# A change to a kernel

A Trainium2 kernel in Tile. Each change is traced through the code before it is run; then its result is given, and at the end why.

## The inputs

From the reference program:

~~~python
D_MODEL = 1024
BATCH = 1
SEQ = 512
DEPTH = 1
GRID_W = 64
CTX_LEN = 256
EPS = 1e-6
N_MOD = 6
SSD_HEADS = 16
SSD_HEAD_DIM = 64
SSD_INNER = SSD_HEADS * SSD_HEAD_DIM
SSD_GROUPS = 2
SSD_REP = SSD_HEADS // SSD_GROUPS
SSD_STATE = 128
SSD_CONV = 5
SSD_CHUNK = 128
SSD_XBC = SSD_INNER + 2 * SSD_GROUPS * SSD_STATE
CONV_DIM = 768
CONV_WIDTH = 31
POOL_DIM = 768
POOL_WINDOWS = (2, 4, 8, 16)
POOL_GROUPS = len(POOL_WINDOWS)
POOL_GROUP_DIM = POOL_DIM // POOL_GROUPS
POOL_OUT_DIM = D_MODEL // POOL_GROUPS
N_BRANCH = 3
FFN_HIDDEN = -(-(8 * D_MODEL) // (3 * 256)) * 256
IN_WIDTHS = (SSD_INNER, SSD_XBC, 2 * SSD_HEADS, 2 * CONV_DIM, POOL_DIM, N_BRANCH * D_MODEL)
IN_DIM = sum(IN_WIDTHS)
SPLIT_POINTS = tuple(int(v) for v in np.cumsum(IN_WIDTHS)[:-1])
kernel_name = 'hybrid_ssd_conformer_pool_dit_block'
_first_inputs = setup_inputs
~~~

The reference program's inputs, by name, type and shape:

~~~text
x: float32 [1, 512, 1024]
c: float32 [1, 1024]
ctx: float32 [1, 256, 1024]
c_ctx: float32 [1024]
w_ada: float32 [1, 1024, 6144]
b_ada: float32 [1, 6144]
norm1_g: float32 [1, 1024]
norm2_g: float32 [1, 1024]
w_in: float32 [1, 1024, 7968]
ssd_conv_w: float32 [1, 5, 1536]
ssd_conv_b: float32 [1, 1536]
ssd_a_log: float32 [1, 2, 16]
ssd_dt_bias: float32 [1, 2, 16]
ssd_d: float32 [1, 16]
ssd_norm_g: float32 [1, 1024]
ssd_w_out: float32 [1, 1024, 1024]
cv_dw_w: float32 [1, 31, 768]
cv_dw_b: float32 [1, 768]
cv_ln_g: float32 [1, 768]
cv_ln_b: float32 [1, 768]
cv_w_out: float32 [1, 768, 1024]
pool_w: float32 [1, 4, 192, 256]
pool_scale: float32 [1, 1024]
w_out: float32 [1, 1024, 1024]
ffn_w_gate: float32 [1, 1024, 2816]
ffn_w_up: float32 [1, 1024, 2816]
ffn_w_down: float32 [1, 2816, 1024]
final_g: float32 [1024]
~~~

## The kernel

This version passes the check below.

~~~python
from collections import deque
from contextlib import ExitStack
import concourse.bass as bass
import concourse.tile as tile
from concourse import mybir
from concourse._compat import with_exitstack
F32 = mybir.dt.float32
F32R = mybir.dt.float32r
AF = mybir.ActivationFunctionType
ALU = mybir.AluOpType
P = 128
T = 512
TC = 256
KT = 8
EPS = 1e-6
NFF = 22
VEC_FIELDS = [
    ("b_ada", 48),
    ("norm1_g", 8),
    ("norm2_g", 8),
    ("final_g", 8),
    ("conv_b", 12),
    ("conv_w", 60),
    ("dw_b", 6),
    ("dw_w", 186),
    ("ln_g", 6),
    ("ln_b", 6),
    ("pool_s", 8),
    ("ssd_g", 8),
    ("rowmask", 4),
]
VEC_OFF = {}
_o = 0
for _n, _w in VEC_FIELDS:
    VEC_OFF[_n] = _o
    _o += _w
NVEC = _o
@with_exitstack
def hybrid_block(ctx, tc, x, cx, cck, cc, wad0, wada, vec, prm, cst, inv, onehot, win, wdt, wcv, wpl, wso, wout, wgu, wdn, out):
    nc = tc.nc
    V = nc.vector
    S = nc.scalar
    PE = nc.tensor
    per = ctx.enter_context(tc.tile_pool(name="per", bufs=1))
    psum = ctx.enter_context(tc.tile_pool(name="psum", bufs=1, space=bass.MemoryType.PSUM))
    dram = ctx.enter_context(tc.tile_pool(name="dram", bufs=1, space=bass.MemoryType.DRAM))
    uid = [0]
    def nm(s):
        uid[0] += 1
        return f"{s}_{uid[0]}"
    def pt(pool, shape, tag, bufs, dt=F32):
        return pool.tile(shape, dt, tag=tag, name=nm(tag), bufs=bufs)
    def mmp():
        return pt(psum, [P, T], "mm", 3)
    def psp():
        return pt(psum, [P, T], "ps", 4)
    def tmp():
        return pt(per, [P, T], "tmp", 4)
    def ldt():
        return pt(per, [P, T], "ld", 3)
    vec_t = per.tile([P, NVEC], F32, tag="vec", name="vec_t")
    nc.scalar.dma_start(vec_t, vec)
    def vc(field, i, n=1):
        o = VEC_OFF[field] + i
        return vec_t[:, o : o + n]
    cst_t = per.tile([P, 5, P], F32, tag="cst", name="cst_t")
    ident, u_inc, l_inc, s_gt, s_lt = (cst_t[:, i, :] for i in range(5))
    inv_t = per.tile([P, 6, 8], F32, tag="inv", name="inv_t")
    prm_t = per.tile([P, 80], F32, tag="prm", name="prm_t")
    ones_t = {}
    for key, val in (("1024", 1.0 / 1024), ("768", 1.0 / 768), ("512", 1.0 / 512), ("1", 1.0)):
        ones_t[key] = per.tile([P, P], F32, tag="ones" + key, name="ones" + key)
        V.memset(ones_t[key], val)
    eps_t = per.tile([P, 1], F32, tag="eps", name="eps_t")
    V.memset(eps_t, EPS)
    mod_l = per.tile([P, 48], F32, tag="modl", name="mod_l")
    mod_c = per.tile([P, 16], F32, tag="modc", name="mod_c")
    m1_l = per.tile([P, 8], F32, tag="m1l", name="m1_l")
    m1_c = per.tile([P, 8], F32, tag="m1c", name="m1_c")
    m2_l = per.tile([P, 8], F32, tag="m2l", name="m2_l")
    neg = per.tile([P, 22], F32, tag="neg", name="neg")
    lng_n, ssg_n, fin_n = neg[:, 0:6], neg[:, 6:14], neg[:, 14:22]
    def load_raw(src, n):
        raw = pt(per, [P, 1024], "wr", 3)
        nc.sync.dma_start(raw[:, :n], src)
        return raw
    def load_unit(src, n=1024):
        with tc.high_priority():
            raw = load_raw(src, n)
            hi = pt(per, [P, 1024], "whi", 3, F32R)
            lo = pt(per, [P, 1024], "wlo", 3, F32R)
            S.copy(hi[:, :n], raw[:, :n])
            V.tensor_tensor(lo[:, :n], raw[:, :n], hi[:, :n], ALU.subtract)
        return hi, lo
    def split(dst_hi, dst_lo, src):
        S.copy(dst_hi, src)
        V.tensor_tensor(dst_lo, src, dst_hi, ALU.subtract)
    def mm3(o, w, col, rhs, first, last):
        hi, lo = w
        rh, rl = rhs
        PE.matmul(o, hi[:, col : col + P], rh, start=first, stop=False)
        PE.matmul(o, hi[:, col : col + P], rl, start=False, stop=False)
        PE.matmul(o, lo[:, col : col + P], rh, start=False, stop=last)
    def rnorm(ms, n, r):
        y0 = tmp()[:, :n]
        S.activation(y0, ms, AF.Abs_reciprocal_sqrt, bias=eps_t)
        a = tmp()[:, :n]
        V.tensor_tensor(a, y0, y0, ALU.mult)
        V.scalar_tensor_tensor(a, ms, EPS, a, ALU.add, ALU.mult)
        V.scalar_tensor_tensor(r, a, 3.0, y0, ALU.subtract, ALU.mult)
    def ada(idx, sil, dst, di, src):
        raw = load_raw(src, 1024)
        V.tensor_tensor_reduce(
            raw, raw, sil, 1.0, vc("b_ada", idx), ALU.mult, ALU.add, dst[:, di : di + 1]
        )
    def mod_scale(dst, t, scale_col, g_col):
        V.scalar_tensor_tensor(dst[:, t : t + 1], scale_col, 1.0, g_col, ALU.add, ALU.mult)
        V.tensor_scalar(dst[:, t : t + 1], dst[:, t : t + 1], -0.5, None, ALU.mult)
    def sq_acc(acc, src, first, n):
        if first:
            S.activation(acc[:, :n], src, AF.Square)
        else:
            q = tmp()[:, :n]
            S.activation(q, src, AF.Square)
            V.tensor_tensor(acc[:, :n], acc[:, :n], q, ALU.add)
    ph1 = ExitStack()
    f1 = ph1.enter_context(tc.tile_pool(name="f1", bufs=1))
    def slot_a():
        return pt(f1, [P, 4, T], "A", 2)
    def slot_b(dt=F32R):
        return pt(f1, [P, T], "B", 12, dt)
    def slot_h(shape):
        return pt(f1, shape, "H", 2)
    def slot_v(shape=None, dt=F32):
        return pt(f1, shape or [P, T], "V", 6, dt)
    def slot_x(shape):
        return pt(per, shape, "X", 1)
    hh = []
    for t in range(KT):
        hh.append((pt(per, [P, T], "hh", 8, F32R), pt(per, [P, T], "hl", 8, F32R)))
    nc.scalar.dma_start(cst_t, cst)
    cct = per.tile([P, KT, 2], F32, tag="cct", name="cct")
    nc.scalar.dma_start(cct, cck)
    xs = []
    for t in range(KT):
        xt = slot_b(F32)
        nc.scalar.dma_start(xt, x[:, t, :])
        xs.append(xt)
    S.activation(cct, cct, AF.Silu)
    nc.scalar.dma_start(inv_t, inv)
    nc.scalar.dma_start(prm_t, prm)
    V.tensor_scalar(lng_n, vc("ln_g", 0, 6), -0.5, None, ALU.mult)
    V.tensor_scalar(ssg_n, vc("ssd_g", 0, 8), -0.5, None, ALU.mult)
    V.tensor_scalar(fin_n, vc("final_g", 0, 8), -0.5, None, ALU.mult)
    def norm_sum(tiles, n):
        acc = pt(per, [P, T], "sum", 1)
        for t, xt in enumerate(tiles):
            sq_acc(acc, xt, t == 0, n)
        ms = psp()[:, :n]
        PE.matmul(ms, ones_t["1024"], acc[:, :n], start=True, stop=True)
        r = acc[:, :n]
        rnorm(ms, n, r)
        return r
    def make_h(xt, r, n, m1, s1, hi, lo):
        u = tmp()[:, :n]
        V.tensor_tensor(u, xt, r, ALU.mult)
        f = tmp()[:, :n]
        S.activation(f, u, AF.Identity, bias=s1, scale=m1)
        split(hi, lo, f)
    def ada_block(blk):
        o = psp()[0:2, :]
        for hf in range(2):
            raw = slot_a() if hf == 0 else slot_h([P, 4, T])
            nc.sync.dma_start(raw, wad0[blk, :, 4 * hf : 4 * hf + 4, :])
            for k in range(4):
                PE.matmul(o, cct[:, 4 * hf + k, :], raw[:, k, :], start=hf + k == 0, stop=hf + k == 4)
        sb = tmp()[0:2, :]
        S.copy(sb, o)
        tp = psp()
        for q in range(4):
            PE.transpose(tp[:, 2 * q : 2 * q + 2], sb[:, q * P : (q + 1) * P], ident[0:2, 0:2])
        t3 = tp[:, 0:8].rearrange("p (q c) -> p q c", c=2)
        bi = blk * 4
        V.tensor_tensor(mod_l[:, bi : bi + 4], t3[:, :, 0], vc("b_ada", bi, 4), ALU.add)
        V.tensor_tensor(mod_c[:, bi : bi + 4], t3[:, :, 1], vc("b_ada", bi, 4), ALU.add)
    r = norm_sum(xs, T)
    for half in range(2):
        ada_block(2 + half)
        ada_block(half)
        hs = slice(4 * half, 4 * half + 4)
        ss = slice(8 + 4 * half, 12 + 4 * half)
        for m1, mod in ((m1_l, mod_l), (m1_c, mod_c)):
            V.scalar_tensor_tensor(m1[:, hs], mod[:, ss], 1.0, vc("norm1_g", 4 * half, 4), ALU.add, ALU.mult)
            V.tensor_scalar(m1[:, hs], m1[:, hs], -0.5, None, ALU.mult)
        for t in range(4 * half, 4 * half + 4):
            make_h(xs[t], r, T, m1_l[:, t : t + 1], mod_l[:, t : t + 1], *hh[t])
    bg = deque()
    def add_bg(name, gen):
        bg.append((name, gen))
    def pump(us):
        while us > 0 and bg:
            try:
                us -= next(bg[0][1])
            except StopIteration:
                bg.popleft()
    def need(name):
        while any(b[0] == name for b in bg):
            pump(0.1)
    def win_tile(i):
        w = load_unit(win[i])
        o = mmp()
        for k in range(KT):
            mm3(o, w, k * P, hh[k], k == 0, k == KT - 1)
        return o
    acc_cv = [slot_a(), slot_a()]
    def acv(j):
        return acc_cv[j // 3][:, j % 3, :]
    def conv31(j, pad):
        accs = [acv(2 * j + e).rearrange("p (r w) -> p r w", w=64) for e in range(2)]
        for e in range(2):
            i = 2 * j + e
            S.activation(
                accs[e], pad[:, e, :, 0:64], AF.Identity, bias=vc("dw_b", i), scale=vc("dw_w", i * 31)
            )
        for k in range(1, 31):
            for e in range(2):
                i = 2 * j + e
                V.scalar_tensor_tensor(
                    accs[e], pad[:, e, :, k : k + 64], vc("dw_w", i * 31 + k), accs[e], ALU.mult, ALU.add
                )
            yield 1.33
    def ln_gen(res):
        mu = psp()
        for j in range(6):
            PE.matmul(mu, ones_t["768"], acv(j), start=j == 0, stop=j == 5)
        acc = pt(per, [P, T], "sum", 1)
        for j in range(6):
            V.tensor_tensor(acv(j), acv(j), mu, ALU.subtract)
            sq_acc(acc, acv(j), j == 0, T)
            yield 1.2
        var = psp()
        PE.matmul(var, ones_t["768"], acc, start=True, stop=True)
        r = acc
        rnorm(var, T, r)
        yield 1.9
        for j in range(6):
            V.tensor_tensor(acv(j), acv(j), r, ALU.mult)
            S.activation(acv(j), acv(j), AF.Silu, bias=vc("ln_b", j), scale=lng_n[:, j : j + 1])
            hi, lo = slot_b(), slot_b()
            split(hi, lo, acv(j))
            res.append((hi, lo))
            yield 1.2
    iw = 0
    for j in range(3):
        pad = slot_h([P, 2, 8, 94])
        nc.gpsimd.memset(pad[:, :, :, 0:15], 0.0)
        nc.gpsimd.memset(pad[:, :, :, 79:94], 0.0)
        for e in range(2):
            ob = win_tile(iw)
            sg = tmp()
            S.activation(sg, ob, AF.Sigmoid)
            pump(3.5)
            oa = win_tile(iw + 1)
            iw += 2
            V.tensor_tensor(
                pad[:, e, :, 15:79],
                oa.rearrange("p (r w) -> p r w", w=64),
                sg.rearrange("p (r w) -> p r w", w=64),
                ALU.mult,
            )
            pump(3.0)
        add_bg("conv31", conv31(j, pad))
    cvy = []
    add_bg("ln", ln_gen(cvy))
    def pool_tile(i, o, res):
        pad = pt(per, [P, 1024], "wr", 3).rearrange("p (r w) -> p r w", w=64)
        nc.gpsimd.memset(pad[:, 0:4, :], 0.0)
        nc.gpsimd.memset(pad[:, 12:16, :], 0.0)
        u = o.rearrange("p (r w) -> p r w", w=64)
        S.copy(pad[:, 4:12, :], u)
        dst = tmp()
        d3 = dst.rearrange("p (r w) -> p r w", w=64)
        def shift_add(r0, r1, d):
            V.tensor_tensor(pad[:, r0:r1, :], pad[:, r0:r1, :], pad[:, r0 + d : r1 + d, :], ALU.add)
        def put(sl, src):
            n = sl.stop - sl.start
            V.tensor_tensor(d3[sl], src, inv_t[sl, i, :].unsqueeze(2).to_broadcast([n, 8, 64]), ALU.mult)
        full, low, high = slice(0, P), slice(0, 64), slice(64, P)
        if i == 0:
            shift_add(3, 11, 1)
            put(full, pad[:, 3:11, :])
        elif i == 1:
            shift_add(2, 12, 1)
            put(low, pad[low, 3:11, :])
            shift_add(2, 10, 2)
            put(high, pad[high, 2:10, :])
        elif i == 2:
            shift_add(2, 12, 1)
            shift_add(2, 10, 2)
            put(full, pad[:, 2:10, :])
        elif i == 5:
            shift_add(4, 8, 4)
            shift_add(4, 6, 2)
            shift_add(4, 5, 1)
            put(full, pad[:, 4:5, :].to_broadcast([P, 8, 64]))
        else:
            shift_add(0, 14, 1)
            shift_add(0, 12, 2)
            shift_add(0, 8, 4)
            if i == 3:
                put(full, pad[:, 0:8, :])
            else:
                put(low, pad[low, 0:8, :])
                put(high, pad[high, 4:5, :].to_broadcast([64, 8, 64]))
        V.tensor_tensor(d3, d3, u, ALU.subtract)
        hi, lo = slot_b(), slot_b()
        split(hi, lo, dst)
        res.append((hi, lo))
    mrg = dram.tile([P, KT, T], F32, name="mrg")
    g0d = dram.tile([P, KT, T], F32, name="g0d")
    ltd = dram.tile([2, P, T], F32, name="ltd")
    hc = []
    def ctx_gen():
        xc = slot_x([P, KT, TC])
        nc.sync.dma_start(xc, cx)
        xs_c = [xc[:, t, :] for t in range(KT)]
        r = norm_sum(xs_c, TC)
        yield 6.0
        for t in range(KT):
            h = pt(f1, [P, 2, TC], "B", 12, F32R)
            make_h(xs_c[t], r, TC, m1_c[:, t : t + 1], mod_c[:, t : t + 1], h[:, 0, :], h[:, 1, :])
            hc.append((h[:, 0, :], h[:, 1, :]))
            yield 1.3
    plp = []
    for half in range(2):
        for i in range(3 * half, 3 * half + 3):
            o = win_tile(iw)
            iw += 1
            pool_tile(i, o, plp)
            pump(0.5)
        if half == 0:
            add_bg("ctx", ctx_gen())
            bg.rotate(1)
        pw = load_unit(wpl[half])
        for m in range(4 * half, 4 * half + 4):
            o = win_tile(iw)
            iw += 1
            sg = tmp()
            S.activation(sg, o, AF.Sigmoid)
            g = m // 2
            oy = mmp()
            for q, kt in enumerate(((0, 1), (1, 2), (3, 4), (4, 5))[g]):
                col = ((g % 2) * 2 + q) * 256 + (m % 2) * P
                mm3(oy, pw, col, plp[kt], q == 0, q == 1)
            gp = tmp()
            V.scalar_tensor_tensor(gp, oy, vc("pool_s", m), sg, ALU.mult, ALU.mult)
            nc.sync.dma_start(mrg[:, m, :], gp)
            pump(4.0)
    need("ctx")
    w = load_unit(wdt)
    o = mmp()
    oc = psp()
    for k in range(KT):
        mm3(o, w, k * P, hh[k], k == 0, k == KT - 1)
    for k in range(KT):
        mm3(oc[:, :TC], w, k * P, hc[k], k == 0, k == KT - 1)
    dts = f1.tile([P, 6, 32], F32, tag="dts", name="dts")
    dte = f1.tile([P, 14, 32], F32, tag="dte", name="dte")
    wdec = f1.tile([P, 6, 32], F32, tag="wdec", name="wdec")
    dta = f1.tile([P, 6, 32], F32, tag="dta", name="dta")
    ea = f1.tile([P, 32], F32, tag="ea", name="ea")
    lt = [f1.tile([P, T], F32R, tag=f"lt{d}", name=f"lt{d}") for d in range(2)]
    rt = f1.tile([P, T], F32R, tag="rt", name="rt")
    rs = f1.tile([P, T], F32, tag="rs", name="rs")
    nc.sync.dma_start(rs, onehot)
    dtr = tmp()
    S.copy(dtr[0:32, :], o[0:32, :])
    dtrc = tmp()
    S.copy(dtrc[0:32, :TC], oc[0:32, :TC])
    pst = psp()
    for z in range(6):
        src = dtr[0:32, z * P : (z + 1) * P] if z < 4 else dtrc[0:32, (z - 4) * P : (z - 3) * P]
        PE.transpose(pst[:, z * 32 : (z + 1) * 32], src, ident[0:32, 0:32])
    def dt_gen():
        n = 192
        v = slot_v()[:, :n]
        V.tensor_tensor(
            v.rearrange("p (z c) -> p z c", c=32),
            pst[:, :n].rearrange("p (z c) -> p z c", c=32),
            prm_t[:, 0:32].unsqueeze(1).to_broadcast([P, 6, 32]),
            ALU.add,
        )
        e = slot_v()[:, :n]
        S.activation(e, v, AF.Abs)
        S.activation(e, e, AF.Exp, scale=-1.0)
        q = slot_v()[:, :n]
        V.tensor_scalar(q, e, 2.0, None, ALU.add)
        V.reciprocal(q, q)
        V.tensor_tensor(e, e, q, ALU.mult)
        yield 2.5
        t2 = slot_v()[:, :n]
        V.tensor_tensor(t2, e, e, ALU.mult)
        V.tensor_scalar(q, t2, 1.0 / 19, None, ALU.mult)
        for c in (17, 15, 13, 11, 9, 7, 5, 3):
            V.scalar_tensor_tensor(q, q, 1.0 / c, t2, ALU.add, ALU.mult)
        V.scalar_tensor_tensor(q, q, 1.0, e, ALU.add, ALU.mult)
        V.tensor_scalar(v, v, 0.0, None, ALU.max)
        dflat = dts.rearrange("p z c -> p (z c)")
        V.scalar_tensor_tensor(dflat, q, 2.0, v, ALU.mult, ALU.add)
        yield 4.0
        S.activation(ea, prm_t[:, 32:64], AF.Exp)
        a = dta
        V.scalar_tensor_tensor(a, dts, -1.0, ea.unsqueeze(1).to_broadcast([P, 6, 32]), ALU.mult, ALU.mult)
        pc = psp()
        p3 = pc[:, :448].rearrange("p (z c) -> p z c", c=32)
        for d, (inc, st) in enumerate(((u_inc, s_gt), (l_inc, s_lt))):
            hs = slice(16 * d, 16 * d + 16)
            PE.matmul(p3[:, 0:4, hs], inc, a[:, 0:4, hs], start=True, stop=True)
            PE.matmul(p3[:, 4:8, hs], st, a[:, 0:4, hs], start=True, stop=True)
            far = 0 if d == 0 else 1
            near = 1 - far
            PE.matmul(p3[:, 8 + near, hs], st, a[:, 4 + near, hs], start=True, stop=True)
            PE.matmul(p3[:, 8 + far, hs], st, a[:, 4 + far, hs], start=True, stop=False)
            PE.matmul(p3[:, 8 + far, hs], ones_t["1"], a[:, 4 + near, hs], start=False, stop=True)
        PE.matmul(p3[:, 10:14, :], ones_t["1"], a[:, 0:4, :], start=True, stop=True)
        S.activation(dte.rearrange("p z c -> p (z c)"), pc[:, :448], AF.Exp)
        V.tensor_tensor(wdec, dts, dte[:, 4:10, :], ALU.mult)
        yield 1.0
        for d, inc in enumerate((u_inc, l_inc)):
            ap = slot_v([P, 4, P])
            V.memset(ap, 0.0)
            a5 = a[:, 0:4, 16 * d : 16 * d + 16].rearrange("p z (u j) -> p z u j", j=4)
            ap5 = ap.rearrange("p z (u j) -> p z u j", j=32)
            for z in range(4):
                V.tensor_copy(ap5[:, z, :, 0:4], a5[:, z])
                V.tensor_copy(ap5[:, z, :, 4:8], a5[:, z])
            pl = psp()
            for z in range(4):
                PE.matmul(pl[:, z * P : (z + 1) * P], ap[:, z, :], inc, start=True, stop=True)
            hi = slot_v(dt=F32R)
            lo = slot_v(dt=F32R)
            S.copy(hi, pl)
            V.tensor_tensor(lo, pl, hi, ALU.subtract)
            hm = tmp()
            S.activation(hm, hi, AF.Identity, bias=vc("rowmask", 2 + d), scale=vc("rowmask", 0))
            V.scalar_tensor_tensor(lt[d], lo, vc("rowmask", 1), hm, ALU.mult, ALU.add)
            nc.sync.dma_start(ltd[d], lt[d].bitcast(F32))
            yield 4.0
    for _ in dt_gen():
        pass
    bt = f1.tile([P, 2, T], F32, tag="bt", name="bt")
    ct = f1.tile([P, 2, T], F32, tag="ct", name="ct")
    btok = f1.tile([P, 4, 2, P], F32, tag="btok", name="btok")
    btokc = f1.tile([P, 2, 2, P], F32, tag="btokc", name="btokc")
    state = {}
    def conv5(i, pads, dsts):
        accs = []
        for pad, n in pads:
            a = slot_v()[:, :n] if n == T else state["cacc"]
            S.activation(a, pad[:, 0:n], AF.Identity, bias=vc("conv_b", i), scale=vc("conv_w", i * 5))
            accs.append(a)
        for k in range(1, 5):
            for (pad, n), a in zip(pads, accs):
                V.scalar_tensor_tensor(a, pad[:, k : k + n], vc("conv_w", i * 5 + k), a, ALU.mult, ALU.add)
            yield 1.1
        for (pad, n), a, d in zip(pads, accs, dsts):
            S.activation(d if d is not None else a, a, AF.Silu)
        return_vals = accs
        state["acc", i] = return_vals
    def xbc_gen(i, pads):
        if i in (8, 9):
            g = i - 8
            yield from conv5(i, pads, [bt[:, g, :], None])
            bc = state.pop(("acc", i))[1]
            tp = psp()
            for z in range(4):
                PE.transpose(tp[:, z * P : (z + 1) * P], bt[:, g, z * P : (z + 1) * P], ident)
            S.copy(btok[:, :, g, :], tp.rearrange("p (z n) -> p z n", n=P))
            tp = psp()
            for z in range(2):
                PE.transpose(tp[:, z * P : (z + 1) * P], bc[:, z * P : (z + 1) * P], ident)
            S.copy(btokc[:, :, g, :], tp[:, :TC].rearrange("p (z n) -> p z n", n=P))
            yield 0.2
        elif i >= 10:
            yield from conv5(i, pads, [ct[:, i - 10, :]])
        else:
            yield from conv5(i, pads, [None, None])
            a, ac = state.pop(("acc", i))
            tp = psp()
            for z in range(4):
                PE.transpose(tp[:, z * P : (z + 1) * P], a[:, z * P : (z + 1) * P], ident)
            S.copy(state["xtok"][:, :, i * P : (i + 1) * P], tp.rearrange("p (z n) -> p z n", n=P))
            tpc = psp()
            for z in range(2):
                PE.transpose(tpc[:, z * P : (z + 1) * P], ac[:, z * P : (z + 1) * P], ident)
            xw = slot_v([P, 2, 2, P])
            for d in range(2):
                V.tensor_tensor(
                    xw[:, d, :, :].rearrange("p z (h c) -> p z h c", c=64),
                    tpc[:, :TC].rearrange("p (z h c) -> p z h c", h=2, c=64),
                    wdec[:, 4:6, 16 * d + 2 * i : 16 * d + 2 * i + 2].unsqueeze(3).to_broadcast([P, 2, 2, 64]),
                    ALU.mult,
                )
            st = psp()
            for d in range(2):
                for z in range(2):
                    PE.matmul(
                        st[:, d * P : (d + 1) * P], btokc[:, z, i // 4, :], xw[:, d, z, :], start=z == 0, stop=z == 1
                    )
            S.copy(state["pinit"][:, :, i * P : (i + 1) * P], st[:, :TC].rearrange("p (d n) -> p d n", n=P))
            yield 1.0
    state["xtok"] = slot_x([P, 4, 1024])
    state["pinit"] = None
    for i in (8, 9, 10, 11, 0, 1, 2, 3, 4, 5, 6, 7):
        lat = i >= 10
        w = load_unit(win[iw])
        iw += 1
        o = mmp()
        for k in range(KT):
            mm3(o, w, k * P, hh[k], k == 0, k == KT - 1)
        pad = slot_v([P, 516])
        V.memset(pad[:, 0:2], 0.0)
        V.memset(pad[:, 514:516], 0.0)
        S.copy(pad[:, 2:514], o)
        pads = [(pad, T)]
        if not lat:
            oc = psp()
            for k in range(KT):
                mm3(oc[:, :TC], w, k * P, hc[k], k == 0, k == KT - 1)
            padc = slot_v([P, 516])
            state["cacc"] = padc[:, 260:516]
            padc = padc[:, 0:260]
            V.memset(padc[:, 0:2], 0.0)
            V.memset(padc[:, 258:260], 0.0)
            S.copy(padc[:, 2:258], oc[:, :TC])
            pads.append((padc, TC))
        if state["pinit"] is None and i == 0:
            need("conv31")
            state["pinit"] = slot_h([P, 2, 1024])
        for _ in xbc_gen(i, pads):
            pass
        pump(1.0)
    need("ln")
    sz = [None, None]
    def z_tile(g, t):
        if sz[g] is None:
            sz[g] = slot_a()
        i = z0 + g * 4 + t
        o = win_tile(i)
        S.activation(sz[g][:, t, :], o, AF.Silu)
    def g0_tile(m):
        o = win_tile(g00 + m)
        sg = tmp()
        S.activation(sg, o, AF.Sigmoid)
        nc.sync.dma_start(g0d[:, m, :], sg)
    def g1_tile(m):
        mr = ldt()
        nc.sync.dma_start(mr, mrg[:, m, :])
        o = win_tile(g10 + m)
        sg = tmp()
        S.activation(sg, o, AF.Sigmoid)
        w = load_unit(wcv[m], 768)
        oy = mmp()
        for k in range(6):
            mm3(oy, w, k * P, cvy[k], k == 0, k == 5)
        V.tensor_tensor(sg, oy, sg, ALU.mult)
        V.tensor_tensor(mr, sg, mr, ALU.add)
        nc.sync.dma_start(mrg[:, m, :], mr)
    g10 = iw
    z0 = iw + 8
    g00 = iw + 16
    y_hl = []
    def ssd_gen(g):
        xtok = state["xtok"]
        pinit = state["pinit"]
        gs = slice(g * 512, (g + 1) * 512)
        prun = slot_h([P, 4, 512])
        def h3(ap):
            return ap.rearrange("p (h c) -> p h c", c=64)
        def bc(ap):
            return ap.unsqueeze(2).to_broadcast([P, 8, 64])
        def heads(d):
            return slice(16 * d + 8 * g, 16 * d + 8 * g + 8)
        def step(d, z, src, dst):
            xw = slot_v()
            V.tensor_tensor(h3(xw), h3(xtok[:, z, gs]), bc(wdec[:, z, heads(d)]), ALU.mult)
            sp = psp()
            PE.matmul(sp, btok[:, z, g, :], xw, start=True, stop=True)
            V.tensor_tensor(h3(dst), h3(src), bc(dte[:, 10 + z, heads(d)]), ALU.mult)
            V.tensor_tensor(dst, dst, sp, ALU.add)
        pb = {3: pinit[:, 1, gs]}
        for z in (3, 2, 1):
            pb[z - 1] = prun[:, z - 1, :]
            step(1, z, pb[z], pb[z - 1])
            yield 1.9
        pf = pinit[:, 0, gs]
        for z in range(4):
            zs = slice(z * P, (z + 1) * P)
            cb = psp()
            PE.matmul(cb[:, :P], bt[:, g, zs], ct[:, g, zs], start=True, stop=True)
            cbm = pt(f1, [P, 2, P], "cbm", 2)
            V.tensor_tensor(cbm[:, 0, :], cb[:, :P], u_inc, ALU.mult)
            V.tensor_tensor(cbm[:, 1, :], cb[:, :P], l_inc, ALU.mult)
            v = slot_v()
            yo = psp()
            PE.matmul(yo, ct[:, g, zs], pf, start=True, stop=True)
            V.tensor_tensor(h3(v), h3(yo), bc(dte[:, z, heads(0)]), ALU.mult)
            v2 = slot_v()
            yo = psp()
            PE.matmul(yo, ct[:, g, zs], pb[z], start=True, stop=True)
            V.tensor_tensor(h3(v2), h3(yo), bc(dte[:, z, heads(1)]), ALU.mult)
            V.tensor_tensor(v, v, v2, ALU.add)
            yield 2.2
            xd = slot_v()
            for h in range(8):
                S.activation(
                    xd[:, h * 64 : (h + 1) * 64],
                    xtok[:, z, g * 512 + h * 64 : g * 512 + (h + 1) * 64],
                    AF.Identity,
                    scale=prm_t[:, 64 + 8 * g + h : 65 + 8 * g + h],
                )
            V.tensor_tensor(v, v, xd, ALU.add)
            if z < 3:
                dst = prun[:, 3, :] if z % 2 == 0 else pinit[:, 0, gs]
                step(0, z, pf, dst)
                pf = dst
            yield 2.5
            for d in range(2):
                for uu in (2 * g, 2 * g + 1):
                    r0 = 32 * uu + 8 + 2 * d
                    nc.sync.dma_start(
                        rs[r0 : r0 + 2, :].rearrange("i (j l) -> i j l", l=P),
                        ltd[d, 32 * uu : 32 * uu + 8, zs].rearrange("(i j) l -> i j l", i=2),
                    )
            hs = slice(64 * g, 64 * g + 64)
            S.copy(rt[hs, :], rs[hs, :])
            y = pt(psum, [P, 4, P], "y", 1)
            for u in range(2):
                uu = 2 * g + u
                pd = []
                for d in range(2):
                    rows = slice(32 * uu, 32 * uu + 32)
                    dp = psp()
                    PE.matmul(dp, lt[d][rows, zs], rt[rows, :], start=True, stop=True)
                    pd.append(dp)
                eb = slot_v()
                S.copy(eb, pd[1])
                V.tensor_tensor(eb, pd[0], eb, ALU.min)
                S.activation(eb, eb, AF.Exp)
                gt = slot_v()
                for j in range(4):
                    h = 8 * g + 4 * u + j
                    js = slice(j * P, (j + 1) * P)
                    S.activation(gt[:, js], cbm[:, 1, :], AF.Identity, scale=dts[:, z, 16 + h : 17 + h])
                    V.scalar_tensor_tensor(
                        gt[:, js], cbm[:, 0, :], dts[:, z, h : h + 1], gt[:, js], ALU.mult, ALU.add
                    )
                V.tensor_tensor(gt, gt, eb, ALU.mult)
                for j in range(4):
                    hg = 4 * u + j
                    ps = slice(64 * (hg % 2), 64 * (hg % 2) + 64)
                    cs = slice(hg * 64, hg * 64 + 64)
                    PE.matmul(y[ps, hg // 2, :], v[:, cs], ident, start=True, stop=False)
                    PE.matmul(
                        y[ps, hg // 2, :],
                        xtok[:, z, g * 512 + hg * 64 : g * 512 + hg * 64 + 64],
                        gt[:, j * P : (j + 1) * P],
                        start=False,
                        stop=True,
                    )
                yield 2.4
            yz = sz[g][:, :, zs]
            V.tensor_tensor(yz, y, yz, ALU.mult)
            sq = slot_v([P, 4, P])
            S.activation(sq, yz, AF.Square)
            V.tensor_tensor(sq[:, 0:2, :], sq[:, 0:2, :], sq[:, 2:4, :], ALU.add)
            ms = psp()
            PE.matmul(ms[:, :P], ones_t["512"], sq[:, 0, :], start=True, stop=False)
            PE.matmul(ms[:, :P], ones_t["512"], sq[:, 1, :], start=False, stop=True)
            r = pt(f1, [P, P], "r128", 1)
            rnorm(ms[:, :P], P, r)
            V.tensor_tensor(yz, yz, r.unsqueeze(1).to_broadcast([P, 4, P]), ALU.mult)
            yield 2.4
        for t in range(4):
            hi, lo = pt(per, [P, T], "hh", 8, F32R), pt(per, [P, T], "hl", 8, F32R)
            f = sz[g][:, t, :]
            S.activation(f, f, AF.Identity, scale=ssg_n[:, 4 * g + t : 4 * g + t + 1])
            split(hi, lo, f)
            y_hl.append((hi, lo))
        yield 2.4
    for t in range(4):
        z_tile(0, t)
    add_bg("ssd0", ssd_gen(0))
    for m in range(8):
        g1_tile(m)
        pump(5.0)
    for t in range(4):
        z_tile(1, t)
        pump(4.0)
    need("ssd0")
    add_bg("ssd1", ssd_gen(1))
    for m in range(8):
        g0_tile(m)
        pump(5.0)
    need("ssd1")
    sil2 = slot_h([P, 1024])
    nc.sync.dma_start(sil2, cc[0:1, :].to_broadcast([P, 1024]))
    S.activation(sil2, sil2, AF.Silu)
    mg = []
    for m in range(8):
        mr, g0 = ldt(), ldt()
        nc.sync.dma_start(mr, mrg[:, m, :])
        nc.sync.dma_start(g0, g0d[:, m, :])
        w = load_unit(wso[m])
        o = mmp()
        for k in range(KT):
            mm3(o, w, k * P, y_hl[k], k == 0, k == KT - 1)
        V.tensor_tensor(g0, o, g0, ALU.mult)
        V.tensor_tensor(mr, g0, mr, ALU.add)
        if m < 6:
            hi, lo = slot_b(), slot_b()
        else:
            a = pt(f1, [P, 4, T], "A", 2, F32R)
            hi, lo = a[:, 0, :], a[:, 1, :]
        split(hi, lo, mr)
        mg.append((hi, lo))
        ada(16 + m, sil2, mod_l, 16 + m, wada[m])
        ada(32 + m, sil2, mod_l, 32 + m, wada[16 + m])
    x1 = slot_x([P, KT, T])
    acc = pt(per, [P, T], "sum", 1)
    for m in range(8):
        xr = ldt()
        nc.sync.dma_start(xr, x[:, m, :])
        w = load_unit(wout[m])
        o = mmp()
        for k in range(KT):
            mm3(o, w, k * P, mg[k], k == 0, k == KT - 1)
        V.scalar_tensor_tensor(x1[:, m, :], o, mod_l[:, 16 + m : 17 + m], xr, ALU.mult, ALU.add)
        sq_acc(acc, x1[:, m, :], m == 0, T)
        ada(24 + m, sil2, mod_l, 24 + m, wada[8 + m])
        mod_scale(m2_l, m, mod_l[:, 32 + m : 33 + m], vc("norm2_g", m))
        if m >= 4:
            for q in (2 * m, 2 * m + 1):
                ada(32 + q, sil2, mod_l, 32 + q, wada[16 + q])
    ph1.close()
    ms = psp()
    PE.matmul(ms, ones_t["1024"], acc, start=True, stop=True)
    r = acc
    rnorm(ms, T, r)
    f2 = ctx.enter_context(tc.tile_pool(name="f2", bufs=1))
    h2 = []
    for t in range(KT):
        hi, lo = pt(per, [P, T], "hh", 8, F32R), pt(per, [P, T], "hl", 8, F32R)
        make_h(x1[:, t, :], r, T, m2_l[:, t : t + 1], mod_l[:, 24 + t : 25 + t], hi, lo)
        h2.append((hi, lo))
    hid = []
    for i in range(NFF):
        wg = load_unit(wgu[i, :, 0:1024])
        og = mmp()
        for k in range(KT):
            mm3(og, wg, k * P, h2[k], k == 0, k == KT - 1)
        sg = tmp()
        S.activation(sg, og, AF.Silu)
        wu = load_unit(wgu[i, :, 1024:2048])
        ou = mmp()
        for k in range(KT):
            mm3(ou, wu, k * P, h2[k], k == 0, k == KT - 1)
        V.tensor_tensor(sg, ou, sg, ALU.mult)
        hi, lo = pt(f2, [P, T], "fh", NFF, F32R), pt(f2, [P, T], "fl", NFF, F32R)
        split(hi, lo, sg)
        hid.append((hi, lo))
    acc = pt(per, [P, T], "sum", 1)
    for m in range(8):
        o = mmp()
        for k0, kn in ((0, 8), (8, 8), (16, 6)):
            w = load_unit(wdn[m, :, k0 * P : (k0 + kn) * P], kn * P)
            for k in range(kn):
                mm3(o, w, k * P, hid[k0 + k], k0 + k == 0, k0 + k == NFF - 1)
        V.scalar_tensor_tensor(x1[:, m, :], o, mod_l[:, 40 + m : 41 + m], x1[:, m, :], ALU.mult, ALU.add)
        sq_acc(acc, x1[:, m, :], m == 0, T)
    ms = psp()
    PE.matmul(ms, ones_t["1024"], acc, start=True, stop=True)
    r = acc
    rnorm(ms, T, r)
    for t in range(KT):
        ot = tmp()
        V.scalar_tensor_tensor(ot, x1[:, t, :], fin_n[:, t : t + 1], r, ALU.mult, ALU.mult)
        nc.sync.dma_start(out[:, t, :], ot)
def _layout(inputs):
    import numpy as np
    f = {k: np.asarray(v) for k, v in inputs.items()}
    def ch(v):
        v = np.asarray(v).reshape(-1, P)
        return v.T
    def act(a):
        return np.ascontiguousarray(a.T.reshape(-1, P, a.shape[0]).transpose(1, 0, 2))
    def tiles(w):
        k, n = w.shape
        t = w.reshape(k // P, P, n // P, P).transpose(2, 1, 0, 3)
        return np.ascontiguousarray(t.reshape(n // P, P, k))
    d = {}
    d["x"] = act(f["x"][0])
    d["cx"] = act(f["ctx"][0])
    d["cck"] = np.ascontiguousarray(np.stack([f["c"][0], f["c_ctx"]], axis=1).reshape(KT, P, 2).transpose(1, 0, 2))
    d["wad0"] = np.ascontiguousarray(f["w_ada"][0][:, :2048].reshape(KT, P, 4, T).transpose(2, 1, 0, 3))
    d["cc"] = np.ascontiguousarray(f["c"].reshape(1, 1024))
    d["wada"] = np.ascontiguousarray(f["w_ada"][0][:, 2048:].T.reshape(32, P, 1024))
    k = np.arange(P)
    rowmask = np.zeros((P, 4), np.float32)
    rowmask[:, 0] = (k % 32) < 4
    rowmask[:, 1] = ((k % 32) >= 4) & ((k % 32) < 8)
    rowmask[:, 2] = ((k % 32) >= 8) & ((k % 32) < 10)
    rowmask[:, 3] = ((k % 32) >= 10) & ((k % 32) < 12)
    cw = f["ssd_conv_w"][0].reshape(5, 12, P).transpose(2, 1, 0).reshape(P, 60)
    dw = f["cv_dw_w"][0].reshape(31, 6, P).transpose(2, 1, 0).reshape(P, 186)
    cols = [
        ch(f["b_ada"]), ch(f["norm1_g"]), ch(f["norm2_g"]), ch(f["final_g"]), ch(f["ssd_conv_b"]), cw,
        ch(f["cv_dw_b"]), dw, ch(f["cv_ln_g"]), ch(f["cv_ln_b"]), ch(f["pool_scale"]), ch(f["ssd_norm_g"]), rowmask,
    ]
    d["vec"] = np.ascontiguousarray(np.concatenate(cols, axis=1))
    row = np.concatenate([f["ssd_dt_bias"].reshape(-1), f["ssd_a_log"].reshape(-1), f["ssd_d"].reshape(-1)])
    d["prm"] = np.ascontiguousarray(np.broadcast_to(row, (P, 80)))
    kk, ll = k[:, None], k[None, :]
    d["cst"] = np.ascontiguousarray(
        np.stack([kk == ll, kk <= ll, kk >= ll, kk > ll, kk < ll], axis=1).astype(np.float32)
    )
    pos = np.arange(8)
    inv = np.zeros((P, 6, 8), np.float32)
    for i in range(6):
        for half in range(2):
            w = (2, 4, 8, 16)[(i * P + half * 64) // 192]
            lo = w // 2
            cnt = np.clip(pos - lo + w, 0, 8) - np.clip(pos - lo, 0, 8)
            inv[half * 64 : half * 64 + 64, i, :] = np.float32(1.0) / cnt.astype(np.float32)
    d["inv"] = inv
    oh = np.zeros((P, 4, P), np.float32)
    for u in range(4):
        for j in range(4):
            oh[32 * u + j, j, :] = -1.0
            oh[32 * u + 4 + j, j, :] = -1.0
    d["onehot"] = oh.reshape(P, 512)
    wt = f["w_in"][0]
    cv = 2592
    order = []
    for i in range(6):
        order += [cv + 768 + i * P, cv + i * P]
    for half in range(2):
        order += [4128 + i * P for i in range(3 * half, 3 * half + 3)]
        order += [4896 + 2048 + i * P for i in range(4 * half, 4 * half + 4)]
    order += [1024 + i * P for i in (8, 9, 10, 11, 0, 1, 2, 3, 4, 5, 6, 7)]
    order += [4896 + 1024 + i * P for i in range(8)]
    order += [i * P for i in range(8)]
    order += [4896 + i * P for i in range(8)]
    win = np.empty((len(order), P, 1024), np.float32)
    for i, o in enumerate(order):
        win[i] = wt[:, o : o + P].reshape(8, P, P).transpose(1, 0, 2).reshape(P, 1024)
    d["win"] = win
    d["wdt"] = np.ascontiguousarray(wt[:, 2560:2688].reshape(8, P, P).transpose(1, 0, 2).reshape(P, 1024))
    d["wcv"] = tiles(f["cv_w_out"][0])
    pw = f["pool_w"][0]
    wpl = np.zeros((2, P, 4, 256), np.float32)
    for g in range(4):
        full = np.zeros((2, P, 256), np.float32)
        if g % 2 == 0:
            full.reshape(256, 256)[:192] = pw[g]
        else:
            full.reshape(256, 256)[64:] = pw[g]
        for q in range(2):
            wpl[g // 2, :, (g % 2) * 2 + q, :] = full[q]
    d["wpl"] = wpl.reshape(2, P, 1024)
    d["wso"] = tiles(f["ssd_w_out"][0])
    d["wout"] = tiles(f["w_out"][0])
    d["wgu"] = np.ascontiguousarray(np.concatenate([tiles(f["ffn_w_gate"][0]), tiles(f["ffn_w_up"][0])], axis=2))
    d["wdn"] = tiles(f["ffn_w_down"][0])
    return d
_ORDER = [
    "x", "cx", "cck", "cc", "wad0", "wada", "vec", "prm", "cst", "inv", "onehot", "win", "wdt", "wcv", "wpl", "wso", "wout", "wgu", "wdn",
]
def kernel(**inputs):
    import numpy as np
    import concourse.bacc as bacc
    from concourse.bass_utils import run_bass_kernel_spmd
    d = _layout(inputs)
    nc = bacc.Bacc("TRN2", target_bir_lowering=False, num_devices=1)
    arrays, args = {}, []
    for name in _ORDER:
        a = np.ascontiguousarray(d[name])
        arrays[f"in_{name}_dram"] = a
        args.append(
            nc.dram_tensor(f"in_{name}_dram", a.shape, mybir.dt.from_np(a.dtype), kind="ExternalInput").ap()
        )
    args.append(nc.dram_tensor("out_0_dram", (P, KT, T), F32, kind="ExternalOutput").ap())
    with tile.TileContext(nc) as tc:
        hybrid_block(tc, *args)
    r = run_bass_kernel_spmd(nc, [arrays], core_ids=[0])
    o = np.asarray(r.results[0]["out_0_dram"])
    return np.ascontiguousarray(o.transpose(2, 1, 0).reshape(1, T, 1024))
~~~

## The check

Each version is built for the chip and then run in the instruction-level simulator with its race detector on. The run must end, and the outputs must be finite and agree with the reference within bounds. A version can fail by a data race, a semaphore race, a deadlock, NaN or inf, wrong values, a read of memory that it has not written, or a refusal by the build. The simulator fills memory that was never written with NaN and refuses most reads of bytes that still belong to an earlier tile. Tile gives a tile its slot at its first write; tiles of one tag take their slots in the order in which the code first writes them, while other ready work may be reordered; a deadlock over slots is found when the kernel is built. The race detector takes semaphore waits and drains, with what follows from them, as order. Queue order serves between TensorE's matmuls and transposes, except in the row-tile case below; on another engine it does not order a compute instruction's write after an earlier compute instruction's read, whatever the distance. It also counts as data races, when nothing orders them, two engines on one PSUM bank and 32-partition quadrant, reads included; two matmuls from different row tiles of one tiling mode into one bank and quadrant; and two Pool instructions in which different Q7 cores both read or both write the same 16 partitions, the cores being counted from each operand's start partition. A wait on an engine's compute instruction covers its earlier compute instructions. Most reads of SBUF or PSUM bytes last written under another tensor's name are refused, padding included.

## Change 1, to the kernel above

~~~diff
--- before.py
+++ after.py
@@ -59,7 +59,7 @@
     def ldt():
         return pt(per, [P, T], "ld", 3)
     vec_t = per.tile([P, NVEC], F32, tag="vec", name="vec_t")
-    nc.scalar.dma_start(vec_t, vec)
+    nc.sync.dma_start(vec_t, vec)
     def vc(field, i, n=1):
         o = VEC_OFF[field] + i
         return vec_t[:, o : o + n]
@@ -85,8 +85,8 @@
         nc.sync.dma_start(raw[:, :n], src)
         return raw
     def load_unit(src, n=1024):
+        raw = load_raw(src, n)
         with tc.high_priority():
-            raw = load_raw(src, n)
             hi = pt(per, [P, 1024], "whi", 3, F32R)
             lo = pt(per, [P, 1024], "wlo", 3, F32R)
             S.copy(hi[:, :n], raw[:, :n])
@@ -138,17 +138,14 @@
     hh = []
     for t in range(KT):
         hh.append((pt(per, [P, T], "hh", 8, F32R), pt(per, [P, T], "hl", 8, F32R)))
-    nc.scalar.dma_start(cst_t, cst)
     cct = per.tile([P, KT, 2], F32, tag="cct", name="cct")
-    nc.scalar.dma_start(cct, cck)
+    nc.sync.dma_start(cct, cck)
+    S.activation(cct, cct, AF.Silu)
     xs = []
     for t in range(KT):
         xt = slot_b(F32)
-        nc.scalar.dma_start(xt, x[:, t, :])
+        nc.sync.dma_start(xt, x[:, t, :])
         xs.append(xt)
-    S.activation(cct, cct, AF.Silu)
-    nc.scalar.dma_start(inv_t, inv)
-    nc.scalar.dma_start(prm_t, prm)
     V.tensor_scalar(lng_n, vc("ln_g", 0, 6), -0.5, None, ALU.mult)
     V.tensor_scalar(ssg_n, vc("ssd_g", 0, 8), -0.5, None, ALU.mult)
     V.tensor_scalar(fin_n, vc("final_g", 0, 8), -0.5, None, ALU.mult)
@@ -167,13 +164,18 @@
         f = tmp()[:, :n]
         S.activation(f, u, AF.Identity, bias=s1, scale=m1)
         split(hi, lo, f)
-    def ada_block(blk):
+    def ada_load(i):
+        if i in (4, 5):
+            raw = xraw[:, i - 4]
+        else:
+            raw = slot_a() if i % 2 == 0 else slot_h([P, 4, T])
+        nc.sync.dma_start(raw, wad0[i])
+        return raw
+    def ada_block(blk, raws):
         o = psp()[0:2, :]
         for hf in range(2):
-            raw = slot_a() if hf == 0 else slot_h([P, 4, T])
-            nc.sync.dma_start(raw, wad0[blk, :, 4 * hf : 4 * hf + 4, :])
             for k in range(4):
-                PE.matmul(o, cct[:, 4 * hf + k, :], raw[:, k, :], start=hf + k == 0, stop=hf + k == 4)
+                PE.matmul(o, cct[:, 4 * hf + k, :], raws[hf][:, k, :], start=hf + k == 0, stop=hf + k == 4)
         sb = tmp()[0:2, :]
         S.copy(sb, o)
         tp = psp()
@@ -184,9 +186,13 @@
         V.tensor_tensor(mod_l[:, bi : bi + 4], t3[:, :, 0], vc("b_ada", bi, 4), ALU.add)
         V.tensor_tensor(mod_c[:, bi : bi + 4], t3[:, :, 1], vc("b_ada", bi, 4), ALU.add)
     r = norm_sum(xs, T)
+    xraw = slot_x([P, 2, 4, T])
     for half in range(2):
-        ada_block(2 + half)
-        ada_block(half)
+        for i, blk in enumerate((2 + half, half)):
+            raws = [ada_load(4 * half + 2 * i + hf) for hf in range(2)]
+            if half + i == 0:
+                nc.sync.dma_start(cst_t, cst)
+            ada_block(blk, raws)
         hs = slice(4 * half, 4 * half + 4)
         ss = slice(8 + 4 * half, 12 + 4 * half)
         for m1, mod in ((m1_l, mod_l), (m1_c, mod_c)):
@@ -194,6 +200,10 @@
             V.tensor_scalar(m1[:, hs], m1[:, hs], -0.5, None, ALU.mult)
         for t in range(4 * half, 4 * half + 4):
             make_h(xs[t], r, T, m1_l[:, t : t + 1], mod_l[:, t : t + 1], *hh[t])
+        if half == 0:
+            pre = [load_unit(win[i]) for i in range(3)]
+    nc.sync.dma_start(inv_t, inv)
+    nc.sync.dma_start(prm_t, prm)
     bg = deque()
     def add_bg(name, gen):
         bg.append((name, gen))
@@ -207,7 +217,7 @@
         while any(b[0] == name for b in bg):
             pump(0.1)
     def win_tile(i):
-        w = load_unit(win[i])
+        w = pre.pop(0) if pre else load_unit(win[i])
         o = mmp()
         for k in range(KT):
             mm3(o, w, k * P, hh[k], k == 0, k == KT - 1)
@@ -802,7 +812,8 @@
     d["x"] = act(f["x"][0])
     d["cx"] = act(f["ctx"][0])
     d["cck"] = np.ascontiguousarray(np.stack([f["c"][0], f["c_ctx"]], axis=1).reshape(KT, P, 2).transpose(1, 0, 2))
-    d["wad0"] = np.ascontiguousarray(f["w_ada"][0][:, :2048].reshape(KT, P, 4, T).transpose(2, 1, 0, 3))
+    wa = f["w_ada"][0][:, :2048].reshape(2, 4, P, 4, T).transpose(3, 0, 2, 1, 4)
+    d["wad0"] = np.ascontiguousarray(wa[[2, 0, 3, 1]].reshape(8, P, 4, T))
     d["cc"] = np.ascontiguousarray(f["c"].reshape(1, 1024))
     d["wada"] = np.ascontiguousarray(f["w_ada"][0][:, 2048:].T.reshape(32, P, 1024))
     k = np.arange(P)
~~~

### Trace

1. Hunks in order.
   - `vec_t` load moves from the scalar queue to sync.
   - In `load_unit`, `load_raw` leaves `tc.high_priority()`. Tags `wr`, `whi` and `wlo` have 3 slots each.
   - `cst_t`, `inv_t` and `prm_t` loads move later and to sync. `cct` and the eight `x` loads move to sync, and the Silu on `cct` comes earlier.
   - `ada_load(i)` is added, with tags `A`, `H` and `X`. `ada_block` takes `raws`.
   - `xraw = slot_x([P, 2, 4, T])` is added. The block loop is rewritten, with the `cst_t` load inside it.
   - `pre` holds three loaded units, popped in `win_tile`.
   - The host layout of `wad0` becomes 8 x P x 4 x T.

2. Moved small loads: does a reader precede its writer? `vec_t` is written before `V.tensor_scalar(lng_n, vc("ln_g", 0, 6), ...)`. `cct` is written by `nc.sync.dma_start(cct, cck)` and then by the in-place Silu. Its first matmul reader is in `ada_block`, later in the code. The Silu needs no other operand. Tile derives the DMA-to-ACT wait from the tile accesses, so sharing the sync queue is not relied on for order. The Trainium skill's DMA page says two DMAs on one queue are not ordered, but no DMA here reads another's bytes.

3. `cst_t`: who first reads `ident`? `norm_sum` uses `ones_t["1024"]` and, in `rnorm`, `eps_t`. Both are memset earlier. The first `ident` read is `PE.transpose(..., ident[0:2, 0:2])` in the first `ada_block`. The condition `half + i == 0` is true only for half 0, i 0, and that DMA stands before the call. The write therefore comes first in trace order, and a RAW dependency exists. The slices `ident, u_inc, ...` taken before the write are only access patterns.

4. `inv_t` and `prm_t`: their first readers are `put` in `pool_tile` and the add of `prm_t[:, 0:32]` in `dt_gen`. Both are far below the new loads. `make_h` reads `m1_l`, `mod_l`, and `xs`, neither of these two.

5. Index arithmetic of `ada_load(4 * half + 2 * i + hf)`.
   - Half 0, i 0, blk 2: indices 0 (`A`) and 1 (`H`).
   - Half 0, i 1, blk 0: indices 2 (`A`) and 3 (`H`).
   - Half 1, i 0, blk 3: indices 4 and 5, `xraw[:, 0]` and `xraw[:, 1]`, each P x 4 x 512.
   - Half 1, i 1, blk 1: indices 6 (`A`) and 7 (`H`).
   
   All eight source blocks are used once, and `wad0[i]` is P x 4 x 512, so the shapes match.

6. Does the host put the matching weights there? `reshape(2, 4, P, 4, T)` splits a row as hf*512 + k*128 + p and a column as blk*512 + t. `transpose(3, 0, 2, 1, 4)` gives blk, hf, p, k, t. `wa[[2, 0, 3, 1]]` reorders the blocks to 2, 0, 3, 1, and the reshape makes index 2*position + hf. Position 2*half + i gives blk 2, 0, 3, 1, exactly the tuple `(2 + half, half)`. The row chunk 4*hf + k agrees with `cct[:, 4 * hf + k, :]`, since `cck` is reshaped `(KT, P, 2)`. The values are the same as before.

7. PSUM group in `ada_block`: `start=hf + k == 0` holds for (0,0) only, and `stop=hf + k == 4` for (1,3) only. Eight matmuls accumulate into one `ps` tile on partitions 0 and 1. The clear and the adds follow the Trainium skill's PSUM rule of a first matmul that resets, then plain accumulation. No other group opens in that bank, because each live PSUM tile has its own bank.

8. Does `xraw` fit and free its slot? Bytes per partition are 2*4*512*4 = 16384. `xtok` is 4*1024*4 = 16384, and `x1` is 8*512*4 = 16384, so the `X` slot does not grow. The first-write order in the tag is `xraw` (half 1), `xc`, `xtok`, `x1`. `xraw`'s last readers are the matmuls of blk 3. `xc` is written in `ctx_gen`, added after the first pool half, so the release depends only on earlier code. Each reader reads only the half written by its own DMA, and both halves are written in full.

9. `A` and `H` (2 slots each): the third `A` tile is index 6 and waits for blk 2's matmuls. The third `H` tile is index 7 and waits likewise. `acc_cv` then takes two `A` slots, released by blk 0 and blk 1. Its first writes are in `conv31`, after those. The conv pads take `H` after index 7, and their regions 0:15, 15:79 and 79:94 are all written before any tap reads. No stale byte is read.

10. Can the three early units lock `wr`, `whi` or `wlo`? `pre` takes 3 of 3 slots in `whi` and `wlo` during half 0. What half 1 needs is `A`, `H`, `X`, `ps`, `tmp`, `hh`, and `hl`: none of the weight tags. Thus `hh[4..7]` can complete. `win_tile(0)` then reads unit 0, and `win_tile(1)` and `win_tile(2)` follow. The fourth `load_unit` occurs in `win_tile(3)`, after unit 0's 24 matmuls in the code, so its slot comes free. The `wr` tiles free after their copy and subtract. No other `load_unit` call falls while `pre` is nonempty, as `load_unit(wpl[half])` comes after 15 tiles.

11. Unit matching: the early units are `win[0]`, `win[1]`, `win[2]`. The first calls are `win_tile(0)`, `win_tile(1)`, then `win_tile(2)` at j 0, e 1. `pre.pop(0)` is first-in first-out, so pairs match. With `pre` empty, `win[i]` loads as before. `pre` is assigned before `win_tile` runs and only mutated, so the closure resolves.

12. Priority change: could a lower-priority raw DMA behind high-priority copies make a cycle? The copies depend on the raw DMA and cannot precede it. Tiles within each tag keep code order, including the `pool_tile` pads and `ada` raws sharing `wr`. In code order, every requested `wr`, `whi` or `wlo` slot is free or is freed by an earlier instruction. If the earliest unissued instruction needs one of these slots, it can therefore always obtain it, and this closes the question for these tags.

13. Engine legality: the new accesses are HWDGE copies DRAM to SBUF in F32, contiguous per partition, plus the existing matmul, copy and subtract. None touches PSUM by DMA, and none casts. The DMAs write 128 partitions with few descriptors, far below the 65,535 limit.

14. Weighing: the riskiest access is the three-unit preload that fills `whi` and `wlo` before `hh[4..7]` exist. It is closed by half 1 using none of those tags and by `w = pre.pop(0) if pre else load_unit(win[i])`. The second risk, the reordered `wad0`, is closed by the index match in step 6. No fault was found, so the forecast is that the version passes.

Verdict before the run: it passes the check (chance of passing: 92 in 100).

### Result

The version passed the check.

## Why change 1 passed

A near version read memory that it had not written, or went out of bounds:

~~~text
RuntimeError: Attempt to read data for sbuf tensor cst_t_65 (id: 7) accessed memory that's uninitialized
~~~

From that version to this one:

~~~diff
--- before.py
+++ after.py
@@ -190,7 +190,8 @@
     for half in range(2):
         for i, blk in enumerate((2 + half, half)):
-            ada_block(blk, [ada_load(4 * half + 2 * i + hf) for hf in range(2)])
+            raws = [ada_load(4 * half + 2 * i + hf) for hf in range(2)]
             if half + i == 0:
                 nc.sync.dma_start(cst_t, cst)
+            ada_block(blk, raws)
         hs = slice(4 * half, 4 * half + 4)
         ss = slice(8 + 4 * half, 12 + 4 * half)
~~~

The easiest place to break was the `cst_t` load, which the change moves from before `norm_sum` into the block loop. The first read of its bytes is `PE.transpose(tp[:, 2 * q : 2 * q + 2], sb[:, q * P : (q + 1) * P], ident[0:2, 0:2])` inside the first `ada_block`, since `ident` is `cst_t[:, 0, :]`. Here `raws = [...]` is built first, then `if half + i == 0: nc.sync.dma_start(cst_t, cst)`, then `ada_block(blk, raws)`. The load is thus traced ahead of the transposes, and Tile makes them wait for it.

The near version called `ada_block(blk, [...])` before the `if`. Its first transposes were traced when nothing had written `cst_t`, so no write existed for them to depend on. Its message names `cst_t_65` as uninitialized, which fits that order; the message does not name the reading instruction, but the transposes are the first readers in the code.

The deciding rule is that, in straight code, Tile gives a read a RAW dependency only on writes traced before it. It follows from the description of Tile's per-instruction tracking and is borne out by the message.

The other new risk, three preloaded units filling `whi` and `wlo`, closes because half 1 uses neither tag and `win_tile` pops them in order.

On a chip. No chip run of this version is shown, and a pass in the simulator leaves that open.

The trace in hindsight. The forecast was right. Step 3 decided it: it placed the `cst_t` DMA before the first `ident` read, exactly where the near version failed. Step 14 nevertheless named the preload as the riskiest access.

Step 9 holds on recount: the `A` loads are 0, 2, 6 and the `H` loads are 1, 3, 7, and `acc_cv` then takes the two `A` slots released by blk 0 and blk 1. 

The result settles the slot doubts of steps 8 to 10 and 12 and the layout of step 6.

To carry over. When a constant's load is moved down next to its first use, check that the load is traced before every call whose body reads it, including reads through slices named earlier.
